# A change to a kernel

A Trainium2 kernel in raw Bass. Each change is traced through the code before it is run; then its result is given, and at the end why.

## The inputs

From the reference program:

~~~python
D_MODEL = 1024
BATCH = 1
SEQ = 512
DEPTH = 1
CONV_WIDTH = D_MODEL
CONV_TAPS = 3
POOL_WIDTH = D_MODEL
POOL_WINDOWS = (2, 4, 8, 16)
N_POOL_GROUPS = len(POOL_WINDOWS)
POOL_GROUP = POOL_WIDTH // N_POOL_GROUPS
N_BRANCHES = 2
IN_COLS = 3 * CONV_WIDTH + POOL_WIDTH + N_BRANCHES * D_MODEL
PEER_HEADS = 8
N_KEYS = 128
N_EXPERTS = N_KEYS * N_KEYS
PEER_TOPK = 16
QUERY_DIM = 256
HALF_QUERY = QUERY_DIM // 2
TOKEN_CHUNK = 128
EPS = 1e-6
kernel_name = "hybrid_shortconv_pool_peer_block"
_drawn_inputs = setup_inputs
def setup_inputs(seed: int = 0) -> dict:
    key = jax.random.key(seed)
    ks = jax.random.split(key, 18)
    f32 = jnp.float32
    L, D = DEPTH, D_MODEL
    nrm = lambda k, shape, sc: (jax.random.normal(k, shape, f32) * sc)
    return {
        "x": jax.random.normal(ks[0], (BATCH, SEQ, D), f32),
        "norm_mix_g": 1.0 + nrm(ks[1], (L, D), 0.02),
        "w_in": nrm(ks[2], (L, D, IN_COLS), D ** -0.5),
        "conv_w": nrm(ks[3], (L, CONV_TAPS, CONV_WIDTH), CONV_TAPS ** -0.5),
        "w_conv_out": nrm(ks[4], (L, CONV_WIDTH, D), CONV_WIDTH ** -0.5),
        "pool_w": nrm(ks[5], (L, N_POOL_GROUPS, POOL_GROUP, POOL_GROUP), POOL_GROUP ** -0.5),
        "pool_scale": 1.0 + nrm(ks[6], (L, POOL_WIDTH), 0.02),
        "w_pool_out": nrm(ks[7], (L, POOL_WIDTH, D), POOL_WIDTH ** -0.5),
        "w_out": nrm(ks[8], (L, D, D), D ** -0.5),
        "norm_ffn_g": 1.0 + nrm(ks[9], (L, D), 0.02),
        "w_query": nrm(ks[10], (L, D, PEER_HEADS * QUERY_DIM), D ** -0.5),
        "sub_keys": nrm(ks[11], (L, PEER_HEADS, 2, N_KEYS, HALF_QUERY), HALF_QUERY ** -0.5),
        "expert_u": nrm(ks[12], (L, N_EXPERTS, D), D ** -0.5),
        "expert_v": nrm(ks[13], (L, N_EXPERTS, D), 0.5),
        "norm_final_g": 1.0 + nrm(ks[14], (D,), 0.02),
    }
def setup_inputs(seed=0):
    import zlib
    import numpy as np
    out = dict(_drawn_inputs(seed))
    spreads = {}
    factors = {}
    for name, (base, spread) in spreads.items():
        noise = np.random.default_rng([zlib.crc32(name.encode()), seed]).standard_normal(out[name].shape)
        drawn = base * np.exp(spread * noise) if base else spread * noise
        out[name] = __import__('jax').numpy.asarray(drawn.astype(out[name].dtype))
    for name, factor in factors.items():
        out[name] = (out[name] * factor).astype(out[name].dtype)
    return out
~~~

## The kernel

This version passes the check below. Parts that the changes do not touch are left out, as marked.

~~~python
from contextlib import ExitStack
import numpy as np
import concourse.bass as bass
import concourse.mybir as mybir
F32, F32R, U32 = mybir.dt.float32, mybir.dt.float32r, mybir.dt.uint32
BF16 = mybir.dt.bfloat16
ALU, ACT, AX = mybir.AluOpType, mybir.ActivationFunctionType, mybir.AxisListType
P = 128
T = 512
D = 1024
NB = D // P
TAPS = 3
WINDOWS = (2, 4, 8, 16)
PAD = max(WINDOWS)
HEADS = 8
TOPK = 16
KEYS = 128
HALVES = 2 * HEADS
CHUNKS = T // P
# ... lines 20 to 24 left out
SLOTS = 4
# ... lines 26 to 30 left out
AT_OUT = AT_GATE + 4 * NB
AT_QUERY = AT_OUT + NB
AT_U = AT_QUERY + HALVES
AT_V = AT_U + KEYS
# ... lines 35 to 42 stand in the diff
CANDS = WIDE + (TOPK - TOP_A) * LOW_B
PAIRS_OF_HEADS = HEADS // 2
TOPK_STEPS = CHUNKS * PAIRS_OF_HEADS - 4
ONEHOT_AT = TOPK_STEPS + 3
ROUND = 2
TOKENS_PER_ROUND = 64
ROUNDS = DT // TOKENS_PER_ROUND
PLAIN_AT = ONEHOT_AT + ROUND * ROUNDS
U_STEPS = KEYS // SLOTS
TOKENS_PER_GROUP = 4
GROUPS_PER_ROUND = TOKENS_PER_ROUND // TOKENS_PER_GROUP
# ... lines 54 to 65 stand in the diff
N_PIECES = DT // PIECE
BLOCK = 4
E2_BLOCK = BLOCK * SLOTS
G_FIRST = (2 * SLOTS - 1, SLOTS)
USES_GATE = NB
USES_OUT = USES_GATE + NB
USES_QUERY = USES_OUT + NB // SLOTS
USES_U = USES_QUERY + HALVES // SLOTS
USES_V = USES_U + U_STEPS
COL_G_MIX, COL_G_FFN, COL_SCALE, COL_CONV = 0, 8, 16, 24
# ... lines 76 to 82 stand in the diff
        return ((first, first + E2_BLOCK),)
    if first + E2_BLOCK <= 0:
        return ((first + KEYS, first + KEYS + E2_BLOCK),)
    return ((first + KEYS, KEYS), (0, first + E2_BLOCK))
def g_pieces(block, m):
    first = G_FIRST[min(block, 2) - 1]
# ... lines 89 to 94 stand in the diff
    def __init__(self, nc, at):
        self.nc, self.at = nc, at
    def __call__(self, name, shape, dtype=F32):
        size = (2 if dtype == BF16 else 4) * int(np.prod(shape[1:]))
        tensor = self.nc.alloc_sbuf_tensor_at(name, shape, dtype, offset=self.at)
        self.at += -(-size // ALIGN) * ALIGN
        return tensor
class Chain:
    def __init__(self, engine, sem):
        self.engine, self.sem, self.count, self.base = engine, sem, 0, 0
    def enter(self, i, per_pass):
        self.start, self.per_pass, self.count = self.base + self.count, per_pass, 0
# ... lines 107 to 109 left out
        self.base, self.count = self.start + passes * self.per_pass, 0
    def did(self, instruction):
        instruction.then_inc(self.sem, 1)
        self.count += 1
    def wait(self):
        self.engine.wait_ge(self.sem, self.base + self.count)
    def hold(self, carrier):
# ... lines 117 to 123 stand in the diff
        h_at = fixed.at
        h_t = fixed("h_t", [P, NB, T])
        w_raw = fixed("w_raw", [P, SLOTS, D])
        w_hi = fixed("w_hi", [P, SLOTS, D], F32R)
        w_lo = fixed("w_lo", [P, SLOTS, D], F32R)
        xn_at = fixed.at
        xn_hi = fixed("xn_hi", [P, NB, T], F32R)
        xn_lo = fixed("xn_lo", [P, NB, T], F32R)
        scratch_at = fixed.at
# ... lines 133 to 138 left out
        ones = fixed("ones", [P, P])
        ident = fixed("ident", [P, P])
# ... lines 141 to 170 left out
        rest = MemoryMap(nc, peer.at)
        act_out = rest("act_out", [P, SLOTS, DT])
        gate_t = rest("gate_t", [P, DT])
        gate_rest = rest("gate_rest", [P, DT])
        best = rest("best", [P, CHUNKS, HEADS, TOPK])
        e1 = rest("e1", [P, CHUNKS, HEADS, TOPK])
        e2 = rest("e2", [P, CHUNKS, HEADS, TOPK])
        denom = rest("denom", [P, CHUNKS, HEADS])
        expert = rest("expert", [P, PAIRS], U32)
        xn_full = MemoryMap(nc, rest.at)("xn_full", [P, NB, T])
        rows = rest("rows", [P, ROW_SLOTS, D])
        x_tok = rest("x_tok", [P, D])
        dots = rest("dots", [P, PAIRS])
        after_topk = MemoryMap(nc, rest.at)
        masks_at = rest.at
# ... lines 186 to 188 left out
        top_i = rest("top_i", [P, 2, 2, 2, 2, TOPK], U32)
        less = rest("less", [P, 4, KEYS])
        cand = rest("cand", [P, 2, CANDS])
        cand_less = rest("cand_less", [P, 2, CANDS])
        pos = rest("pos", [P, 2, 2, 2, TOPK], U32)
        rank = rest("rank", [P, 2, 4, TOPK], BF16)
# ... lines 195 to 200 stand in the diff
        e1_b = in_scratch("e1_b", [P, DT], BF16)
        e2_b = in_scratch("e2_b", [P, DT], BF16)
        gate_b = in_scratch("gate_b", [P, GATE_PARTS, DT], BF16)
        assert in_scratch.at <= scratch_at + 4 * 2 * T
        masks = [region(f"masks{k}", [P, 1 + GATE_PARTS, MASKED // 2, KEYS, 2], BF16)
                 for k, region in enumerate((g_build, MemoryMap(nc, masks_at)))]
# ... lines 207 to 235 left out
        bank = [ctx.enter_context(nc.psum_tensor(f"bank{b}", [P, T], F32)) for b in range(8)]
        def sem(name):
            return ctx.enter_context(nc.semaphore(name))
# ... lines 239 to 255 left out
        xn_h = sem("xn_h")
        xn_l = sem("xn_l")
# ... lines 258 to 263 left out
        q_ready, scored, scores_ready = sem("q_ready"), sem("scored"), sem("scores_ready")
        act_ready = sem("act_ready")
# ... lines 266 to 283 left out
        x_turned, x_tok_ready = sem("x_turned"), sem("x_tok_ready")
        rows_loaded = [sem(f"rows_loaded{k}") for k in range(ROW_SLOTS)]
        wait_carried = sem("wait_carried")
        experts_ready = sem("experts_ready")
# ... lines 288 to 293 stand in the diff
        warmed = sem("warmed")
        held = sem("held")
        dve_step = sem("dve_step")
        block = ctx.enter_context(nc.Block())
        def load_x(engine, k):
            blocks = slice(k * NB // X_PARTS, (k + 1) * NB // X_PARTS)
            engine.dma_start(h_t[:, blocks, :], x_t[:, blocks, :]).then_inc(x_loaded[k], 16)
        @block.sync
        def _(sp):
            def load_raw(source, k, n, slot):
                if not isinstance(n, int) or n >= SLOTS:
                    sp.wait_ge(lo_done, n - SLOTS + 1)
                sp.dma_start(w_raw[:, slot, :], source[ds(k), :, :].rearrange("o p d -> (o p) d")
                             ).then_inc(raw_loaded[slot], 16)
# ... lines 308 to 327 left out
            def load_g(block, piece):
                at = 0
# ... lines 330 to 336 left out
            for piece in range(N_PIECES):
                e2 = KEYS - N_PIECES + piece
                load_raw(u_d, e2, AT_U + e2, e2 % SLOTS)
                load_g(0, piece)
            def load_v_group(g):
                e2 = SLOTS * (g - KEPT_STEPS) % KEYS
                for b in range(SLOTS):
                    load_raw(v_d, e2 + b, SLOTS * g + (AT_V + b), b)
                    if b % 2 == 1 and g >= KEPT_STEPS:
                        sp.wait_ge(af_ready, b + 1 if g == KEPT_STEPS else SLOTS * (g - 1) + b + 1)
                        sp.wait_ge(act_stored[b // 2], 16 * (g - KEPT_STEPS + 1))
# ... lines 348 to 366 left out
            sp.wait_ge(out_ready, 2 * CHUNKS - 1)
            sp.dma_start(out_d[:, CHUNKS - 1, T:], out_sb[:, CHUNKS - 1, T:]).then_inc(out_stored, 16)
            sp.wait_ge(out_stored, 16 * 2 * CHUNKS)
        @block.gpsimd
        def _(pool):
            pool.memset(ones[:], 1.0).then_inc(consts, 1)
            pool.memset(z_pad[:, 0:TAPS - 1], 0.0).then_inc(consts, 1)
            pool.memset(p_pad[:, 0:PAD], 0.0).then_inc(consts, 1)
            pool.memset(ident[:], 0.0).then_inc(consts, 1)
            pool.iota(iota_place[:], pattern=[[1, TOPK], [0, TOPK]], base=0, channel_multiplier=0,
                      allow_small_or_imprecise_dtypes=True).then_inc(consts, 1)
            pool.iota(iota_key[:], pattern=[[1, KEYS], [0, 2]], base=0, channel_multiplier=0,
                      allow_small_or_imprecise_dtypes=True).then_inc(consts, 1)
# ... lines 380 to 404 stand in the diff
                act.activation(warm[:, count - 1:count], ones[:, 0:1], ACT.Sqrt).then_inc(warmed, 1)
            def root(count):
                act.wait_ge(var_ready, count)
                act.activation(stat[:, 1, :], stat[:, 0, :], ACT.Sqrt).then_inc(root_ready, 1)
            def split_weight(n, slot, times):
                act.wait_ge(raw_loaded[slot], 16 * times)
                if not isinstance(n, int) or n >= SLOTS:
                    act.wait_ge(job_done, n - SLOTS + 1)
                act.activation(w_hi[:, slot, :], w_raw[:, slot, :], ACT.Copy).then_inc(hi_done, 1)
# ... lines 414 to 421 left out
            for j in range(NB):
# ... lines 423 to 426 left out
                if j == 0:
                    act.wait_ge(half_loaded, 16)
                    act.activation(w_hi[:, 0, 0:HALF], w_raw[:, 0, 0:HALF], ACT.Copy).then_inc(half_hi, 1)
                if j == 1:
                    act.wait_ge(raw_loaded[0], 16)
                    act.activation(w_hi[:, 0, HALF:], w_raw[:, 0, HALF:], ACT.Copy).then_inc(hi_done, 1)
# ... lines 433 to 441 left out
            act.activation(row_stat[:], bank[5][:], ACT.Copy).then_inc(spread_copied, 1)
            def norm_block(j):
                act.wait_ge(xn_f, j + 1)
                act.activation(xn_hi[:, j, :], scratch[:, j % 2, :], ACT.Copy).then_inc(xn_h, 1)
# ... lines 446 to 449 left out
            def u_high(i):
                act.wait_ge(uf_ready, i + 1)
                act.activation(u_hi[:, ds(i), :].rearrange("p o t -> p (o t)"), u_f[:], ACT.Copy).then_inc(uh_ready, 1)
# ... lines 453 to 481 left out
            with act.Fori(0, NB) as i:
# ... lines 483 to 489 left out
                act.activation(merged_hi[:, ds(i), :], scratch[:, 0, :], ACT.Copy).then_inc(gh_ready, 1)
# ... lines 491 to 498 left out
            def copy_scores(i, b):
                act.wait_ge(scored, SLOTS * i + (b + 1))
                act.activation(scores[:, :, ds(SLOTS * i + b), :].rearrange("p c o n -> p c (o n)"),
                               bank[4 + b][:].rearrange("p (c n) -> p c n", c=CHUNKS),
                               ACT.Copy).then_inc(scores_ready, 1)
            def query_tile(i, b):
                act.wait_ge(job_done, SLOTS * i + (AT_QUERY + b + 1))
                act.activation(q_sb[:, b, :], bank[b][:], ACT.Copy).then_inc(q_ready, 1)
# ... lines 507 to 513 left out
            act.activation(row_stat[:], bank[6][:], ACT.Copy).then_inc(spread_copied, 1)
# ... lines 515 to 523 left out
            for j in range(NB):
# ... lines 525 to 527 left out
                else:
                    act.wait_ge(job_done, AT_QUERY + HALVES)
                act.activation(xn_hi[:, j, :], xn_full[:, j, :], ACT.Copy).then_inc(xn_h, 1)
            query_tile(HALVES // SLOTS - 1, SLOTS - 1)
            copy_scores(HALVES // SLOTS - 1, SLOTS - 1)
            for k in range(2):
                act.wait_ge(x_turned, k + 1)
                act.activation(x_tok[:, k * T:(k + 1) * T], bank[4 + k][:], ACT.Copy).then_inc(x_tok_ready, 1)
            def gelu_tile(step, b):
                act.wait_ge(job_done, SLOTS * step + (AT_U + b + 1))
                stored = not isinstance(step, int) or step < U_STEPS - KEPT_STEPS
                to = act_out[:, b, :]
                if not isinstance(step, int) or 0 < step < U_STEPS - KEPT_STEPS:
                    act.wait_ge(act_stored[b // 2], 16 * step)
                elif step == U_STEPS - 1:
# ... lines 543 to 549 stand in the diff
                    act.dma_start(act_dram[ds(SLOTS // 2 * step + b // 2), :, :].rearrange("o p t -> (o p) t"),
                                  act_out[:, b - 1:b + 1, :].rearrange("p b t -> p (b t)")
                                  ).then_inc(act_stored[b // 2], 16)
            def copy_g(s, q):
# ... lines 554 to 557 left out
                act.activation(g_sb[:, k, :, t:t + TOKENS_PER_GROUP].rearrange("p e t -> p t e"),
                               bank[4 + q % SLOTS][:].rearrange("p (t e) -> p t e", e=KEYS),
                               ACT.Copy).then_inc(g_copied, 1)
            def store_g(s, k):
                act.wait_ge(g_copied, GROUPS_PER_ROUND * s + (SLOTS + 8 * (k + 1)))
                act.dma_start(g_dram[:, ds(2 * s + k), :, :].rearrange("p o e t -> p (o e) t"),
                              g_sb[:, k, :, :]).then_inc(g_stored[k], 16)
            def g_round(s):
                for b in range(ROUND * SLOTS):
                    gelu_tile(ROUND * s + (ONEHOT_AT + b // SLOTS), b % SLOTS)
                    for q in (2 * b, 2 * b + 1):
# ... lines 569 to 576 stand in the diff
            for b in range(SLOTS // 2):
                gelu_tile(TOPK_STEPS, b)
            act.wait_ge(shifted, 1)
            for c in range(CHUNKS):
# ... lines 581 to 588 left out
            for k, turned_to in enumerate((e1_b[:], e2_b[:], gate_t[:])):
                act.wait_ge(turned, k + 1)
                act.activation(turned_to, bank[4 + k][:, 0:DT], ACT.Copy).then_inc(turned_copied, 1)
            act.activation(gate_b[:, 0, :], bank[6][:, 0:DT], ACT.Copy).then_inc(turned_copied, 1)
            act.wait_ge(turned_copied, 4)
            act.sem_inc(g_copied, SLOTS)
# ... lines 595 to 602 stand in the diff
                    gelu_tile(step, b)
            def split_a(m, b):
                act.wait_ge(af_ready, m + 1)
                act.activation(a_hi[:, b, :], a_f[:, b % 2, :], ACT.Copy).then_inc(ah_ready, 1)
            for b in range(SLOTS):
                gelu_tile(U_STEPS - 1, b)
                split_a(b, b)
            def v_group(g):
# ... lines 611 to 624 stand in the diff
            with act.Fori(gelu_dots_at + 1, U_STEPS) as g:
                v_group(g)
            load_root_table(3)
            def row_squares(c, half):
                act.activation(scratch[:, half, :], final_sum(c, half), ACT.Square,
                               accum_out=row_sum[:, c, half:half + 1]).then_inc(row_squared, 1)
            for c in range(CHUNKS):
                for half in range(2):
                    if c == 0:
                        act.wait_ge(v_rows_used, PAIRS)
# ... lines 635 to 641 left out
            act.wait_ge(row_factor, CHUNKS)
            act.activation(out_sb[:, CHUNKS - 1, 0:T], out_tok[:, 0:T], ACT.Copy,
                           scale=row_norm[:, 4, CHUNKS - 1:CHUNKS]).then_inc(last_ready, 1)
            act.wait_ge(last_ready, 1)
            act.dma_start(out_d[:, CHUNKS - 1, 0:T], out_sb[:, CHUNKS - 1, 0:T]).then_inc(out_stored, 16)
        @block.tensor
        def _(pe):
            def k_block(tensor, slot, k):
                return tensor[:, slot, k * P:(k + 1) * P]
            def tile_product(n, b, uses, act_hi, act_lo, parts=None, base=0, tokens=slice(0, T), used=None,
# ... lines 652 to 657 left out
                for k in range(NB):
# ... lines 659 to 667 left out
                    last = pe.matmul(out, lo, x_hi, start=False, stop=k == NB - 1)
                    if used is not None and k < NB - 1:
                        last.then_inc(used, 1)
                last.then_inc(job_done, 1)
            def sum_squares(to, source, j):
                for c in range(CHUNKS):
                    last = pe.matmul(bank[to][:, c * NB + j:c * NB + j + 1], source[:, c * P:(c + 1) * P],
                                     ones[:, 0:1], start=True, stop=True)
                last.then_inc(summed, 1)
            def spread_inverse(to, count):
                pe.wait_ge(diag_ready, count)
                pe.matmul(bank[to][:], ones[:], row_stat[:], start=True, stop=True).then_inc(spread, 1)
# ... lines 680 to 693 left out
            for g in range(N_POOL):
# ... lines 695 to 697 left out
                for jo in range(2):
                    to = bank[4 + 2 * (g % 2) + jo]
                    for ki in range(2):
# ... lines 701 to 704 left out
                        last = pe.matmul(to[:], lo, x_hi, start=False, stop=ki == 1)
                last.then_inc(job_done, 1)
# ... lines 707 to 716 left out
            def score(i, b):
                pe.wait_ge(q_ready, SLOTS * i + (b + 1))
                for c in range(CHUNKS):
                    last = pe.matmul(bank[4 + b][:, c * KEYS:(c + 1) * KEYS], q_sb[:, b, c * P:(c + 1) * P],
                                     keys_t[:, ds(SLOTS * i + b), :].rearrange("p o n -> p (o n)"),
                                     start=True, stop=True)
                last.then_inc(scored, 1)
# ... lines 724 to 750 left out
            pe.wait_ge(scores_ready, SLOTS * last_group + 2)
            for k in range(2):
                for j in range(4 * k, 4 * k + 4):
                    last = pe.transpose(bank[4 + k][:, (j - 4 * k) * P:(j - 4 * k + 1) * P], xn_full[:, j, 0:GT],
                                        ident[:])
                last.then_inc(x_turned, 1)
# ... lines 757 to 764 stand in the diff
            for b in range(SLOTS // 2):
                u_tile(ONEHOT_AT - 1, b)
            pe.wait_ge(x_tok_ready, 2)
            pe.wait_ge(gates_ready, 1)
            for k, tensor in enumerate((e1, e2, best)):
                for c in range(1, CHUNKS):
                    last = pe.transpose(bank[4 + k][:, (c - 1) * P:c * P],
                                        tensor[:, c, :, :].rearrange("p h r -> p (h r)"), ident[:])
                last.then_inc(turned, 1)
# ... lines 774 to 776 left out
            with pe.Fori(0, ROUNDS) as s:
                for b in range(ROUND * SLOTS):
                    u_tile(ROUND * s + (ONEHOT_AT + b // SLOTS), b % SLOTS)
                    for q in (2 * b, 2 * b + 1):
# ... lines 781 to 784 left out
                        for t in range(TOKENS_PER_GROUP):
                            pair, lane = divmod(TOKENS_PER_GROUP * (q % 4) + t, 2)
                            for k in range(GATE_PARTS):
                                last = pe.matmul(bank[4 + q % SLOTS][:, t * KEYS:(t + 1) * KEYS],
                                                 held[:, 0, pair, :, lane], held[:, 1 + k, pair, :, lane],
                                                 start=k == 0, stop=k == GATE_PARTS - 1)
                        last.then_inc(onehots_used, 1)
# ... lines 792 to 804 left out
            def v_tile(g, b, first=False):
                v_ready(g, b)
                for c in range(1, CHUNKS):
                    for half in range(2):
                        if first and V_BANK[c] < SLOTS:
                            pe.wait_ge(bank_free[V_BANK[c] + half], USES_V + 1)
                        last = v_half(c, half, b, first=first)
                last.then_inc(job_done, 1)
            def residual(c, half):
                for k in range(SLOTS):
                    last = pe.matmul(bank[V_BANK[c] + half][:, k * P:(k + 1) * P],
# ... lines 816 to 834 left out
            for c in range(1, CHUNKS):
                for half in range(2):
                    for b in range(SLOTS - FINAL_TILES, SLOTS):
                        last = v_half(c, half, b, final=b == SLOTS - 1)
                    last.then_inc(acc_done, 1)
        @block.vector
        def _(dve):
# ... lines 842 to 897 left out
            for j in range(2, NB):
                dve.wait_ge(squared, j + 1)
                chain.wait()
                add = dve.tensor_tensor(squares[:, 0, :], squares[:, 0, :], squares[:, j, :], ALU.add)
# ... lines 902 to 1066 left out
            def search(c, i, at, splits):
                keep, v = at
                rows_of = [(k, k // 2, k % 2) for k in range(4)]
                row = lambda k: scores[:, c, 4 * i + k, :]
                top = lambda u: best[:, c, 2 * i + u, :]
                index = lambda half, u: top_i[:, keep, half, v, u, :]
# ... lines 1073 to 1109 left out
            def decode(c, heads, keep, split):
# ... lines 1111 to 1119 left out
                chain.wait()
# ... lines 1121 to 1123 left out
                chain.wait()
                chain.did(dve.scalar_tensor_tensor(rank[:, 1, :, :], low_b, 0.0, high_b, ALU.add, ALU.add))
                chain.wait()
# ... lines 1127 to 1131 left out
                chain.wait()
# ... lines 1133 to 1135 left out
                for count in (8, 4, 2):
                    chain.wait()
                    low, high = (found[:, :, at:at + count, :] for at in (0, count))
                    chain.did(dve.tensor_tensor(low, low, high, ALU.add))
                chain.wait()
# ... lines 1141 to 1150 left out
            for j in range(NB):
                dve.scalar_tensor_tensor(xn_full[:, j, :], h_t[:, j, :], params[:, COL_G_FFN + j:COL_G_FFN + j + 1],
                                         row_stat[:], ALU.mult, ALU.mult).then_inc(xn_f, 1)
                if j == 1 or j == 5:
                    q_split(0, 2 + j // 4)
            def last_x():
                for j in range(NB):
                    dve.wait_ge(xn_h, NB + j + 1)
                    dve.tensor_tensor(xn_lo[:, j, :], xn_full[:, j, :], xn_hi[:, j, :].bitcast(F32), ALU.subtract
                                      ).then_inc(xn_l, 1)
            def of(split, step):
                return [lambda b=b: split(step, b) for b in range(SLOTS)]
            def dot(r, slot, times):
# ... lines 1164 to 1172 stand in the diff
            dve.wait_ge(scores_ready, 2 * SLOTS)
            search(0, 1, (0, 1), of(q_split, 2))
            decode(0, 0, 0, none)
            search(1, 0, (1, 0), [none] * SLOTS)
            dve.wait_ge(scores_ready, 3 * SLOTS)
            a, b, c, d = of(q_split, 3)
            search(0, 2, (0, 0), [a, lambda: (b(), last_x()), c, d])
            dve.wait_ge(scores_ready, HALVES)
# ... lines 1181 to 1183 left out
            chain.wait()
# ... lines 1185 to 1188 left out
            for n in range(1, TOPK_STEPS):
                chunk, i = 1 + n // PAIRS_OF_HEADS, n % PAIRS_OF_HEADS
                at = (1 - n // 2 % 2, n % 2)
                a, b, c, d = of(u_split, n)
                if n % 2 == 0:
                    search(chunk, i, at, [a, b, c, d])
                    if n == 2:
                        dve.wait_ge(x_tok_ready, 2)
                    u_dots(rows_done, DOTS_TOPK)
                    rows_done += DOTS_TOPK
                else:
# ... lines 1200 to 1205 stand in the diff
            dve.tensor_tensor(best[:], best[:], over_ranks(denom), ALU.subtract).then_inc(shifted, 1)
            def before_masks(n):
                first = rows_done + sum(DOTS_BEFORE[:n])
                u_split(TOPK_STEPS + n // SLOTS, n % SLOTS)
                u_dots(first, DOTS_BEFORE[n])
            for b in range(SLOTS - 1):
                before_masks(b)
            dve.wait_ge(exp_ready, CHUNKS)
            chain.did(dve.tensor_reduce(denom[:], best[:], AX.X, ALU.add))
            chain.wait()
            chain.did(dve.reciprocal(denom[:], denom[:]))
            chain.wait()
            dve.tensor_tensor(best[:], best[:], over_ranks(denom), ALU.mult).then_inc(gates_ready, 1)
            before_masks(SLOTS - 1)
            def mask_keys(n, tokens, buffer):
                shape = [P, MASKED // 2, KEYS, 2]
                keys = iota_key[:].unsqueeze(1).broadcast_to(shape)
                at = lambda tensor: tensor[:, tokens].rearrange("p (s x) -> p s x", x=2).unsqueeze(2).broadcast_to(shape)
                dve.tensor_tensor(masks[buffer][:, GATE_PARTS], keys, at(e2_b), ALU.is_equal).then_inc(keys_masked, 1)
                dve.tensor_tensor(masks[buffer][:, 0], keys, at(e1_b), ALU.is_equal)
            def mask_gates(n, tokens, buffer):
                shape = [P, MASKED // 2, KEYS, 2]
                dve.wait_ge(keys_masked, n + 1)
                for k in range(GATE_PARTS):
# ... lines 1230 to 1238 stand in the diff
                            dve.wait_ge(onehots_used, SLOTS * n)
                            mask_keys(n, tokens, n % 2)
                        else:
                            mask_gates(n, tokens, n % 2)
# ... lines 1243 to 1248 left out
            chain.wait()
            chain.did(dve.tensor_copy(gate_b[:, 1, :], gate_rest[:]))
            chain.wait()
            chain.did(dve.tensor_tensor(gate_b[:, 2, :], gate_rest[:], gate_b[:, 1, :], ALU.subtract))
            chain.wait()
# ... lines 1254 to 1267 left out
            def mask_a(g, b):
                m = SLOTS * g + b
                if g < KEPT_STEPS:
                    dve.wait_ge(act_ready, SLOTS * (U_STEPS - KEPT_STEPS + g) + b + 1)
                    source = kept_at(g, b)
                else:
                    dve.wait_ge(act_loaded[b // 2], 16 * (g - KEPT_STEPS + 1))
                    source = act_in[:, b, :]
                if b == 0 and g % BLOCK == 0:
                    block = g // BLOCK
                    dve.wait_ge(g_loaded[block % 2], 16 * N_PIECES * sum(
# ... lines 1279 to 1281 left out
                dve.tensor_tensor(a_f[:, b % 2, :].rearrange("p (c t) -> p c t", t=PIECE),
                                  source.rearrange("p (c t) -> p c t", t=PIECE),
                                  g_in[g // BLOCK % 2][:, :, g % BLOCK * SLOTS + b, :], ALU.mult).then_inc(af_ready, 1)
# ... lines 1285 to 1292 left out
            def v_row(r, slot, times):
                dve.wait_ge(rows_loaded[slot], 16 * times)
                if r > 0:
                    dve.wait_ge(v_rows_used, r)
                dve.scalar_tensor_tensor(out_tok[:], rows[:, slot, :], dots[:, ds(r)], out_tok[:], ALU.mult, ALU.add
                                         ).then_inc(v_rows_used, 1)
            def v_split(g, b):
# ... lines 1300 to 1306 stand in the diff
                v_split(m // SLOTS, m % SLOTS)
                if m < SLOTS + dots_left:
                    u_dots(ROWS_V + m - SLOTS, 1)
                if m == first_row - 1:
                    dve.wait_ge(tok_opened, 2)
                    dve.wait_ge(dots_gelu, 1)
# ... lines 1313 to 1319 stand in the diff
            def gained(out, c, half, factor):
                return dve.scalar_tensor_tensor(out, final_sum(c, half), factor, gain[:, half * T:(half + 1) * T],
                                                ALU.mult, ALU.mult)
            for c in range(CHUNKS):
# ... lines 1324 to 1332 left out
                chain.wait()
                dve.wait_ge(row_total, c + 1)
                chain.did(dve.scalar_tensor_tensor(n, y, total, y, ALU.mult, ALU.mult))
                chain.wait()
                dve.tensor_scalar(factor, n, -3.0 * D, y, ALU.add, ALU.mult).then_inc(row_factor, 1)
# ... lines 1338 to 1344 left out
def kernel(x, norm_mix_g, w_in, conv_w, w_conv_out, pool_w, pool_scale, w_pool_out, w_out, norm_ffn_g,
# ... lines 1346 to 1354 left out
    arrays = {
# ... lines 1356 to 1367 left out
        "gain": np.broadcast_to(a["norm_final_g"], (P, D)),
    }
    arrays = {k: np.ascontiguousarray(v) for k, v in arrays.items()}
    nc = bacc.Bacc("TRN2", target_bir_lowering=False, num_devices=1)
    aps = [nc.dram_tensor(k, v.shape, F32, kind="ExternalInput").ap() for k, v in arrays.items()]
# ... lines 1373 to 1378 stand in the diff
~~~

## The check

Each version is built for the chip and then run in the instruction-level simulator with its race detector on. The run must end, and the outputs must be finite and agree with the reference within bounds. A version can fail by a data race, a semaphore race, a deadlock, NaN or inf, wrong values, a read of memory that it has not written, or a refusal by the build. The simulator fills memory that was never written with NaN and refuses most reads of bytes that still belong to an earlier tile.

## Change 1, to the kernel above

~~~diff
--- before.py
+++ after.py
@@ -35,8 +35,14 @@
 N_TILES = AT_V + KEYS
 GT = P
 DT = T - GT
-DENSE = slice(GT, T)
 PAIRS = HEADS * TOPK
+EXTRA = 16
+SHARED = 8
+EXTRA_GROUPS = EXTRA // SHARED
+SPREAD = P // SHARED
+DU = DT - EXTRA
+DENSE = slice(GT, T - EXTRA)
+U_ROWS = PAIRS + EXTRA
 ROW_SLOTS = 4
 TOP_A, LOW_B = 4, 4
 WIDE = TOP_A * TOPK
@@ -54,12 +60,16 @@
 MASKED = 16
 MASKS_PER_ROUND = TOKENS_PER_ROUND // MASKED
 GATE_PARTS = 3
-DOTS_TOPK = 3
+DOTS_TOPK = 2
 DOTS_BEFORE = (1, 1, 1, 1, 1, 1, 1, 2, 1, 1, 1, 1)
 DOTS_ROUND = (1, 1, 1, 1, 1, 1, 1, 2)
-DOTS_PLAIN = (2, 2, 1, 2)
+DOTS_PLAIN = (2, 2, 2, 2)
 ROWS_V = (DOTS_TOPK * (TOPK_STEPS // 2 - 1) + sum(DOTS_BEFORE) + ROUNDS * sum(DOTS_ROUND)
           + (U_STEPS - 1 - PLAIN_AT) * sum(DOTS_PLAIN))
+EXTRA_FIRST = DOTS_TOPK * (TOPK_STEPS // 2 - 1) + sum(DOTS_BEFORE)
+EXTRA_END = EXTRA_FIRST + EXTRA
+EXTRA_SHOWN = EXTRA_FIRST - sum(DOTS_BEFORE) + ROW_SLOTS
+assert EXTRA_END <= EXTRA_FIRST + 2 * sum(DOTS_ROUND) and EXTRA == MASKED
 KEPT_STEPS = 5
 assert U_STEPS - KEPT_STEPS >= PLAIN_AT and KEPT_STEPS == 5
 PIECE = 32
@@ -76,7 +86,7 @@
 COL_INV = COL_CONV + TAPS * NB
 N_PARAMS = COL_INV + PAD
 V_BANK = (6, 4, 0, 2)
-FINAL_TILES = 2
+FINAL_TILES = 3
 def g_spans(block):
     first = SLOTS * (BLOCK * block - KEPT_STEPS)
     if first >= 0:
@@ -89,6 +99,10 @@
     tiles = E2_BLOCK - first
     done = lambda n: -(-N_PIECES * n // tiles) if n > 0 else 0
     return range(done(m - first), done(m - first + 1))
+def u_row(q):
+    if EXTRA_FIRST <= q < EXTRA_END:
+        return True, q - EXTRA_FIRST
+    return False, q if q < EXTRA_FIRST else q - EXTRA
 def ds(i, n=1):
     return bass.ds(i, n)
 class MemoryMap:
@@ -117,7 +131,7 @@
         self.wait()
         self.engine.sem_inc(carrier, 1)
 def build(nc, x_t, params_d, w_in_d, pool_d, gate_d, w_out_d, query_d, keys_d, u_d, v_d, u_rows, gain_d, out_d,
-          act_dram, g_dram):
+          act_dram, g_dram, index_dram, extra_dram):
     ctx = ExitStack()
     with ctx:
         fixed = MemoryMap(nc, -(-nc.sbuf_base // ALIGN) * ALIGN)
@@ -195,6 +209,15 @@
         parts = rest("parts", [P, 4, 4, TOPK], U32)
         top_b = rest("top_b", [P, 8 * TOPK, 2], BF16)
         found = rest("found", [P, 8, TOPK, TOPK], BF16)
+        small = MemoryMap(nc, masks_at + 2 * (1 + GATE_PARTS) * MASKED * KEYS)
+        expert_last = small("expert_last", [P, PAIRS], U32)
+        expert_extra = small("expert_extra", [P, EXTRA], U32)
+        dots_extra = small("dots_extra", [P, EXTRA])
+        extra_t = small("extra_t", [P, EXTRA])
+        assert small.at <= nc.sbuf_usable_end and small.at >= max(rest.at, after_topk.at)
+        beside_xn = MemoryMap(nc, xn_at)
+        x_extra = [beside_xn(f"x_extra{h}", [P, NB, T])[:, :, 0:GT] for h in range(EXTRA_GROUPS)]
+        assert beside_xn.at <= scratch_at
         assert max(rest.at, after_topk.at) <= nc.sbuf_usable_end and gate_loop.at <= nc.sbuf_usable_end
         g_build = MemoryMap(nc, fixed.at)
         in_scratch = MemoryMap(nc, scratch_at)
@@ -288,6 +311,10 @@
         v_rows_used = sem("v_rows_used")
         rows_used = sem("rows_used")
         dots_gelu = sem("dots_gelu")
+        extra_turned, x_extra_ready = sem("extra_turned"), sem("x_extra_ready")
+        last_ready_index, index_stored, index_loaded = sem("last_ready_index"), sem("index_stored"), sem("index_loaded")
+        extra_gelu, extra_stored, extra_loaded = sem("extra_gelu"), sem("extra_stored"), sem("extra_loaded")
+        ones_set, extra_laid = sem("ones_set"), sem("extra_laid")
         var_ready, root_ready = sem("var_ready"), sem("root_ready")
         diag_ready = sem("diag_ready")
         spread, spread_copied = sem("spread"), sem("spread_copied")
@@ -380,25 +407,38 @@
             pool.wait_ge(consts, 6)
             pool.affine_select(out=ident[:], in_=ident[:], compare_op=ALU.not_equal, fill=1.0, base=0,
                                pattern=[[-1, P]], channel_multiplier=1).then_inc(consts, 1)
-            def gather(table, r, slot):
+            def gather(table, index, slot):
                 pool.indirect_dma_start(out=rows[:, slot, :], out_offset=None,
                                         in_=table.rearrange("a p d -> (a p) d"),
-                                        in_offset=bass.IndirectOffsetOnAxis(ap=expert[:, r:r + 1], axis=0)
+                                        in_offset=bass.IndirectOffsetOnAxis(ap=index, axis=0)
                                         ).then_inc(rows_loaded[slot], 16)
             pool.wait_ge(experts_ready, 1)
             pool.wait_ge(x_turned, 2)
-            for r in range(PAIRS):
-                if r >= ROW_SLOTS:
-                    pool.wait_ge(rows_used, r - ROW_SLOTS + 1)
+            pool.wait_ge(extra_turned, 2 * EXTRA_GROUPS)
+            for q in range(U_ROWS):
+                if q == EXTRA_SHOWN:
+                    pool.wait_ge(last_ready_index, 1)
+                    pool.dma_start(index_dram, expert_last[P - EXTRA:, :]).then_inc(index_stored, 16)
+                if q == EXTRA_SHOWN + ROW_SLOTS:
+                    pool.wait_ge(index_stored, 16)
+                    for h in range(EXTRA_GROUPS):
+                        pool.dma_start(expert_extra[:, h * SHARED:(h + 1) * SHARED],
+                                       index_dram[h * SHARED:(h + 1) * SHARED, :].rearrange(
+                                           "t (q j) -> (t q) j", j=SHARED)).then_inc(index_loaded, 16)
+                if q == EXTRA_FIRST:
+                    pool.wait_ge(index_loaded, 16 * EXTRA_GROUPS)
+                if q >= ROW_SLOTS:
+                    pool.wait_ge(rows_used, q - ROW_SLOTS + 1)
                 pool.sem_inc(wait_carried, 1)
-                gather(u_rows, r, r % ROW_SLOTS)
+                kind, r = u_row(q)
+                gather(u_rows, (expert_extra if kind else expert)[:, r:r + 1], q % ROW_SLOTS)
             for r in range(PAIRS):
                 if r < ROW_SLOTS:
-                    pool.wait_ge(rows_used, PAIRS - ROW_SLOTS + r + 1)
+                    pool.wait_ge(rows_used, U_ROWS - ROW_SLOTS + r + 1)
                 else:
                     pool.wait_ge(v_rows_used, r - ROW_SLOTS + 1)
                 pool.sem_inc(wait_carried, 1)
-                gather(v_d, r, r % ROW_SLOTS)
+                gather(v_d, expert[:, r:r + 1], r % ROW_SLOTS)
         @block.scalar
         def _(act):
             def load_root_table(count):
@@ -543,7 +583,10 @@
                     act.wait_ge(act_stored[b // 2], 16 * (U_STEPS - KEPT_STEPS))
                 elif not stored:
                     to = kept_at(step - (U_STEPS - KEPT_STEPS), b)
-                act.activation(to, bank[b][:, DENSE], ACT.Gelu).then_inc(act_ready, 1)
+                if not stored and step < U_STEPS - 1:
+                    act.activation(to[:, DU:], ones[:, 0:EXTRA], ACT.Copy).then_inc(ones_set, 1)
+                    act.wait_ge(ones_set, SLOTS * (step - (U_STEPS - KEPT_STEPS)) + b + 2)
+                act.activation(to[:, 0:DU], bank[b][:, DENSE], ACT.Gelu).then_inc(act_ready, 1)
                 split_weight(SLOTS * step + (AT_U + SLOTS + b), b, step + (AT_U // SLOTS + 2))
                 if stored and b % 2 == 1:
                     act.wait_ge(act_ready, SLOTS * step + (b + 1))
@@ -569,8 +612,26 @@
                         copy_g(s, q)
                     if b % SLOTS == SLOTS - 1:
                         store_g(s, b // SLOTS)
+            def lay_extra(h):
+                tokens = xn_full[:, :, T - EXTRA + h * SHARED:T - EXTRA + (h + 1) * SHARED]
+                act.activation(x_extra[h].rearrange("p j (t q) -> p j t q", q=SPREAD),
+                               tokens.unsqueeze(3).broadcast_to([P, NB, SHARED, SPREAD]), ACT.Copy
+                               ).then_inc(extra_laid, 1)
+            def copy_extra(h):
+                for k in range(2):
+                    act.wait_ge(extra_turned, 2 * h + k + 1)
+                    act.activation(x_extra[h][:, SLOTS * k:SLOTS * (k + 1), :],
+                                   bank[6 - 2 * h + k][:].rearrange("p (j d) -> p j d", d=P), ACT.Copy
+                                   ).then_inc(x_extra_ready, 1)
+            for h in range(EXTRA_GROUPS):
+                lay_extra(h)
+            act.activation(act_out[:, :, DU:], ones[:, 0:SLOTS * EXTRA].rearrange("p (b t) -> p b t", b=SLOTS), ACT.Copy
+                           ).then_inc(ones_set, 1)
+            act.wait_ge(ones_set, 1)
             for b in range(SLOTS):
                 gelu_tile(0, b)
+                if b < EXTRA_GROUPS:
+                    copy_extra(b)
             with act.Fori(1, TOPK_STEPS) as step:
                 for b in range(SLOTS):
                     gelu_tile(step, b)
@@ -595,8 +656,19 @@
             for b in range(SLOTS // 2, SLOTS):
                 gelu_tile(TOPK_STEPS + 2, b)
             g_round(0)
-            with act.Fori(1, ROUNDS - 1) as s:
+            with act.Fori(1, ROUNDS - 3) as s:
                 g_round(s)
+            act.wait_ge(rows_used, EXTRA_END)
+            act.activation(dots_extra[:], dots_extra[:], ACT.Gelu).then_inc(extra_gelu, 1)
+            act.wait_ge(extra_gelu, 1)
+            for h in range(EXTRA_GROUPS):
+                act.dma_start(extra_dram[h * SHARED:(h + 1) * SHARED, :].rearrange("t (q j) -> (t q) j", j=SHARED),
+                              dots_extra[:, h * SHARED:(h + 1) * SHARED]).then_inc(extra_stored, 16)
+            g_round(ROUNDS - 3)
+            act.wait_ge(extra_stored, 16 * EXTRA_GROUPS)
+            act.dma_start(extra_t[:], extra_dram.rearrange("t p -> p t"), allow_slow_non_contiguous=True
+                          ).then_inc(extra_loaded, 16)
+            g_round(ROUNDS - 2)
             g_round(ROUNDS - 1)
             for step in range(PLAIN_AT, U_STEPS - 1):
                 for b in range(SLOTS):
@@ -611,14 +683,14 @@
                 for b in range(SLOTS):
                     split_weight(SLOTS * g + (AT_V + b), b, g + (AT_V // SLOTS + 1))
                     split_a(SLOTS * g + b, b)
-            gelu_dots_at = (SLOTS + PAIRS - ROWS_V) // SLOTS
+            gelu_dots_at = (SLOTS + U_ROWS - ROWS_V) // SLOTS
             for g in range(1, gelu_dots_at + 1):
                 v_group(g)
             for half in range(2):
                 act.wait_ge(h_turned, half + 1)
                 act.activation(out_tok[:, half * T:(half + 1) * T], bank[V_BANK[0] + half][:], ACT.Copy
                                ).then_inc(tok_opened, 1)
-            act.wait_ge(rows_used, PAIRS)
+            act.wait_ge(rows_used, U_ROWS)
             act.activation(dots[:], dots[:], ACT.Gelu).then_inc(dots_gelu, 1)
             act.wait_ge(gain_loaded, 16)
             act.activation(gain[:], gain[:], ACT.Copy, scale=-0.5 / D).then_inc(gain_scaled, 1)
@@ -757,8 +829,21 @@
             score(last_group, SLOTS - 1)
             def u_tile(step, b, parts=None):
                 tile_product(SLOTS * step + (AT_U + b), b, step + (USES_U + 1), xn_hi, xn_lo, parts, NB, tokens=DENSE)
+            def turn_extra(h):
+                pe.wait_ge(extra_laid, h + 1)
+                for k in range(2):
+                    for j in range(SLOTS * k, SLOTS * (k + 1)):
+                        last = pe.transpose(bank[6 - 2 * h + k][:, (j - SLOTS * k) * P:(j - SLOTS * k + 1) * P],
+                                            x_extra[h][:, j, :], ident[:])
+                    last.then_inc(extra_turned, 1)
             for b in range(SLOTS):
                 u_tile(0, b, xn_l if b == 0 else None)
+                if b < EXTRA_GROUPS:
+                    if b == 0:
+                        pe.wait_ge(scores_ready, HALVES)
+                    else:
+                        pe.wait_ge(x_tok_ready, 2)
+                    turn_extra(b)
             with pe.Fori(1, ONEHOT_AT - 1) as step:
                 for b in range(SLOTS):
                     u_tile(step, b)
@@ -1164,9 +1249,17 @@
                 dve.wait_ge(rows_loaded[slot], 16 * times)
                 dve.scalar_tensor_tensor(rows[:, slot, :], rows[:, slot, :], 1.0, x_tok[:], ALU.mult, ALU.mult,
                                          accum_out=dots[:, ds(r)]).then_inc(rows_used, 1)
+            def dot_extra(r, slot, times):
+                dve.wait_ge(rows_loaded[slot], 16 * times)
+                row = rows[:, slot, :].rearrange("p (j d) -> p j d", d=P)
+                dve.scalar_tensor_tensor(row, row, 1.0, x_extra[r // SHARED], ALU.mult, ALU.mult,
+                                         accum_out=dots_extra[:, r:r + 1]).then_inc(rows_used, 1)
             def u_dots(first, count):
-                for r in range(first, first + count):
-                    dot(r, r % ROW_SLOTS, r // ROW_SLOTS + 1)
+                for q in range(first, first + count):
+                    kind, r = u_row(q)
+                    if q == EXTRA_FIRST:
+                        dve.wait_ge(x_extra_ready, 2 * EXTRA_GROUPS)
+                    (dot_extra if kind else dot)(r, q % ROW_SLOTS, q // ROW_SLOTS + 1)
             none = lambda: None
             dve.wait_ge(scores_ready, SLOTS)
             search(0, 0, (0, 0), of(q_split, 1))
@@ -1200,6 +1293,9 @@
                     search(chunk, i, at, [a, b, c, none])
                     decode(chunk, 2 * (i - 1), at[0], d)
             chain.wait()
+            dve.scalar_tensor_tensor(expert_last[:], e2[:, CHUNKS - 1, :, :].rearrange("p h r -> p (h r)"), float(KEYS),
+                                     e1[:, CHUNKS - 1, :, :].rearrange("p h r -> p (h r)"), ALU.mult, ALU.add
+                                     ).then_inc(last_ready_index, 1)
             over_ranks = lambda tensor: tensor[:].unsqueeze(3).broadcast_to([P, CHUNKS, HEADS, TOPK])
             chain.did(dve.tensor_copy(denom[:].unsqueeze(3), best[:, :, :, 0:1]))
             chain.wait()
@@ -1230,9 +1326,24 @@
                     gates = gate_b[:, k, tokens].rearrange("p (s x) -> p s x", x=2).unsqueeze(2).broadcast_to(shape)
                     last = dve.tensor_tensor(masks[buffer][:, 1 + k], masks[buffer][:, GATE_PARTS], gates, ALU.mult)
                 last.then_inc(masks_ready, 1)
+            def extra_gates():
+                last = slice(DT - EXTRA, DT)
+                dve.wait_ge(extra_loaded, 16)
+                chain.did(dve.tensor_tensor(gate_t[:, last], gate_t[:, last], extra_t[:], ALU.mult))
+                chain.wait()
+                chain.did(dve.tensor_copy(gate_b[:, 0, last], gate_t[:, last]))
+                chain.wait()
+                chain.did(dve.tensor_tensor(gate_rest[:, last], gate_t[:, last], gate_b[:, 0, last], ALU.subtract))
+                chain.wait()
+                chain.did(dve.tensor_copy(gate_b[:, 1, last], gate_rest[:, last]))
+                chain.wait()
+                chain.did(dve.tensor_tensor(gate_b[:, 2, last], gate_rest[:, last], gate_b[:, 1, last], ALU.subtract))
+                chain.wait()
             def dve_round(s):
                 for b in range(ROUND * SLOTS):
                     n = MASKS_PER_ROUND * s + b // 2 + 1
+                    if n == DT // MASKED - 1 and b % 2 == 0:
+                        extra_gates()
                     if n < DT // MASKED:
                         tokens = slice(MASKED * n, MASKED * (n + 1))
                         if b % 2 == 0:
@@ -1300,7 +1411,7 @@
                 mask_a(g, b)
                 split_weight(SLOTS * g + (AT_V + b), b)
                 mask_lo(SLOTS * g + b, b)
-            dots_left = PAIRS - ROWS_V
+            dots_left = U_ROWS - ROWS_V
             first_row = SLOTS + dots_left + 2
             v_done = 0
             for m in range(SLOTS, KEYS):
@@ -1313,7 +1424,7 @@
                     chain.did(dve.tensor_tensor(dots[:], dots[:], flat(best), ALU.mult))
                     chain.wait()
                 while m >= first_row and v_done < min(PAIRS, -(-PAIRS * (m - first_row + 1) // (KEYS - 1 - first_row))):
-                    v_row(v_done, v_done % ROW_SLOTS, (PAIRS + v_done) // ROW_SLOTS + 1)
+                    v_row(v_done, v_done % ROW_SLOTS, (U_ROWS + v_done) // ROW_SLOTS + 1)
                     v_done += 1
             assert v_done == PAIRS
             dve.wait_ge(gain_scaled, 1)
@@ -1373,6 +1484,8 @@
     out = nc.dram_tensor("out", (P, CHUNKS, D), F32, kind="ExternalOutput").ap()
     act_dram = nc.dram_tensor("act_dram", (KEYS // 2, P, 2 * DT), F32, kind="Internal").ap()
     g_dram = nc.dram_tensor("g_dram", (P, N_PIECES, KEYS, PIECE), F32, kind="Internal").ap()
-    build(nc, *aps, out, act_dram, g_dram)
+    index_dram = nc.dram_tensor("index_dram", (EXTRA, PAIRS), mybir.dt.uint32, kind="Internal").ap()
+    extra_dram = nc.dram_tensor("extra_dram", (EXTRA, PAIRS), F32, kind="Internal").ap()
+    build(nc, *aps, out, act_dram, g_dram, index_dram, extra_dram)
     got = run_bass_kernel_spmd(nc, [arrays], core_ids=[0]).results[0]["out"]
     return np.ascontiguousarray(got.transpose(1, 0, 2)).reshape(1, T, D)
~~~

### Trace

1. Hunks in order.
- Constants: `DU`=368, `DENSE`=128:496, `U_ROWS`=144; dot counts; `EXTRA_FIRST`, `EXTRA_END`, `EXTRA_SHOWN`; `FINAL_TILES` 3; `u_row`.
- `build`: two more DRAM tensors.
- SBUF: `expert_last`, `expert_extra`, `dots_extra`, `extra_t` above `masks_at`; `x_extra[0..1]` placed from `xn_at`. New semaphores.
- Pool: 144 u-row gathers plus an index round trip through `index_dram`.
- ACT: ones in columns 368:384 of the activation tiles, `lay_extra`, `copy_extra`, rounds peeled, round trip through `extra_dram`, `gelu_dots_at`.
- PE: `turn_extra` into banks 6,7 and 4,5.
- DVE: `dot_extra`, `expert_last`, `extra_gates`, v-row offsets.

2. Counts. Top-k dots are 2*(12//2-1)=10 and `DOTS_BEFORE` sums to 13, so `EXTRA_FIRST`=23, `EXTRA_END`=39, `EXTRA_SHOWN`=14. Rounds give 6*9=54 and the plain steps 4*8=32, so `ROWS_V`=109. `dots_left`=35, `first_row`=41, `gelu_dots_at`=39//4=9. The assert 39 <= 23+18=41 holds. Row q=23 gives (True,0), q=38 gives (True,15), q=39 gives (False,23), q=143 gives (False,127). All 128 columns of `dots` get written. The last extra dot falls in DVE round 1.

3. Pool circular waits. At q=14 the queue waits for `last_ready_index`. DVE's top-k dots are only rows 0..9, whose gathers precede q=14, and `expert_last` follows those dots. No cycle. At q=18 `index_stored` is awaited; gathers up to 17 are issued and the index store needs no further DVE step. At q=23 `index_loaded` reaches 32, the full count of both loads. The two loads share one semaphore, but only the full total is awaited, which the Trainium skill's DMA page accepts.

4. Layout. `expert_last[112:]` is chunk 3, tokens 496..511. The load puts row h*8+t, pair q*8+j at partition t*16+q, column h*8+j. `lay_extra` repeats token t in columns t*16+q, and the transpose moves those columns to partitions. `dot_extra` with r=h*8+j uses `x_extra[r // 8]`. They agree. The store inverts the map, and `t p -> p t` gives [pair, token], the layout of `gate_t`.

5. ACT rounds. `Fori(1, 3)` runs 1 and 2, then 3, 4, 5 explicitly. The wait `rows_used >= 39` needs only DVE round 1, before ACT round 3. DVE reaches `extra_gates` at n=23, s=5, b=4, and ACT issues `extra_t` before round 4. No circular wait appears. `ones_set`: the first write gives 1; step 27, b=0 increments to 2 and waits for 0+0+2=2; step 30, b=3 waits for 12+3+2=17 and has 17. Step 31 is excluded and falls under the `act_out` store wait. Widths: 384-368=16, equal to `EXTRA`.

6. Banks. `turn_extra(0)` writes banks 6,7 after `scores_ready >= HALVES`, so the last score copies are done. `turn_extra(1)` writes 4,5 after `x_tok_ready >= 2`. Each group is drained by `copy_extra`, which waits 2h+k+1. Later transposes into 4,5,6 wait for `gates_ready`, which depends on ACT's exponentials, queued after these copies.

7. `rows` and `xn_full` both start at one `rest.at`. `lay_extra` reads `xn_full`; could a gather overwrite it? Pool waits `extra_turned >= 4`, and PE waited `extra_laid` before that. Closed.

8. `x_extra` placement. Each [P,8,512] fp32 tensor takes 16384 bytes, so `x_extra[0]` is the bytes of `xn_hi[:, :, 0:128]` and `x_extra[1]` those of `xn_lo[:, :, 0:128]`. Does PE still need them? `u_tile` reads tokens 128:496 only, and query tiles finished before ACT passed `job_done >= AT_QUERY + HALVES`. PE is closed.

9. Does DVE still need them? `last_x` runs for each j: `dve.wait_ge(xn_h, NB + j + 1)`, then `dve.tensor_tensor(xn_lo[:, j, :], xn_full[:, j, :], xn_hi[:, j, :].bitcast(F32), ALU.subtract)`. It reads all 512 tokens of `xn_hi` and writes all 512 of `xn_lo`, tokens 0:128 included; the change leaves this untouched. Its completion is signalled by `xn_l` = 1..8 for this pass plus the base 8, i.e. 9..16.

10. What does ACT wait for before `lay_extra(0)`? Its queue runs: `xn_hi` copies (xn_h up to 16), `query_tile(3,3)`, `copy_scores(3,3)`, two `x_tok` copies on `x_turned`, then `lay_extra(0)` and `lay_extra(1)`. `lay_extra` has no wait. The candidate indirect edges are `job_done >= AT_QUERY + 16`, `scored >= 16` and `x_turned >= 2`. The first is already met before `last_x` can start, since ACT's `xn_hi` copies required it. `x_turned` is raised after PE's wait `scores_ready >= 14` and transposes of `xn_full`. `score(3,3)` waits `q_ready`, from ACT. None waits on `xn_l`.

11. Could weight splitting give the edge? `last_x` sits between splits b and c of `of(q_split, 3)`. Since `last_x` needs all 16 query tiles, those splits must be for the u tiles, else the passing kernel would hang. If the left-out tail of `query_tile` splits u tile 3, its load needs `lo_done >= AT_U + 3 - SLOTS + 1`, that is AT_U, which query tile 15's split satisfies before `last_x`. No edge from `last_x` comes that way. The PE lines 724 to 750 are left out, but the first printed consumer of `xn_l` is `u_tile(0, b, xn_l if b == 0 else None)`, after the last score.

12. The first ACT wait that covers `last_x` is in `gelu_tile(0, 0)`: `act.wait_ge(job_done, ... AT_U + b + 1)`. It stands after both `lay_extra` calls. PE's wait inside `u_tile(0,0)` precedes `turn_extra(0)` but orders PE, not ACT's earlier write. So ACT's write of `xn_hi` tokens 0:128 is unordered against DVE's read, and its write of `xn_lo` tokens 0:128 against DVE's write. The engines run independently, so nothing else orders them. If DVE is late, `xn_lo` values replace the laid tokens of group 1 as well.

13. `act_out[:, :, DU:]` is now written before `gelu_tile(0)`'s wait too; whether earlier readers of those bytes are finished depends on left-out lines. `extra_gates` waits for `extra_loaded` and orders its own chain with `chain.wait()`. These do not alter the finding.

14. Ranking: the ACT/DVE overlap on `xn_hi` and `xn_lo` comes first, before any gather or dot, and the missing edge exists on every schedule. Counts, layouts and the round trips hold. The forecast is a data race between `lay_extra` and `last_x`; the residual doubt is an unseen PE wait on `xn_l` ahead of the last scores.

Verdict before the run: it fails with a data race (chance of passing: 17 in 100).

### Result

The version failed with a data race.

~~~text
RaceCondition: Single-core race (core 0)
WRITE(x_extra0_114) without proper synchronization with prior op READ(xn_hi_53) which is DVE instruction #456, but this WRITE is only synchronized with DVE instructions through #384.
Prior Instruction I-7508 : DVE TensorTensor wait:S[xn_h]>=9 out=[dt.float32r@xn_lo_54_set:[[4096, 128], [1, 512]]] in=[dt.float32@xn_full_94_set:[[4096, 128], [1, 512]], dt.float32@xn_hi_53_set:[[4096, 128], [1, 512]]] op=AluOpType.subtract  update:S[xn_l]++1
Current Instruction I-2820 : ACT Activation out=[dt.float32@x_extra0_114_set:[[4096, 128], [512, 8], [1, 128]]] in=[dt.float32@xn_full_94_set+496:[[4096, 128], [512, 8], [1, 8], [0, 16]], 0, 1, 0] func=ActivationFunctionType.Copy  update:S[extra_laid]++1
~~~

## Trying a fix

Steps 9 to 12 found this: ACT's I-2820 writes `x_extra0` over `xn_hi` bytes that `last_x`'s I-7508 reads; ordering reaches DVE #384, not #456. ACT must wait for `xn_l` at `2 * NB` before the first `lay_extra`; that also covers `x_extra[1]` over `xn_lo`.

~~~diff
--- before.py
+++ after.py
@@ -624,4 +624,5 @@
                                    bank[6 - 2 * h + k][:].rearrange("p (j d) -> p j d", d=P), ACT.Copy
                                    ).then_inc(x_extra_ready, 1)
+            act.wait_ge(xn_l, 2 * NB)
             for h in range(EXTRA_GROUPS):
                 lay_extra(h)
~~~

Sixteen counts of `xn_l` mean that all eight `last_x` subtractions have finished, so both overlays become ordered. No new cycle is likely: `gelu_tile(0, 0)` already needs `u_tile(0, 0)`, which consumes the same parts, and PE reaches `turn_extra` only after that tile. The remaining risk is a second fault behind this one, in the round trips, the `FINAL_TILES` change or left-out lines. Chance of passing: 72 in 100.

The patched version passed the check.

The pass bears out the missing order. The patch cures the fault: all of `last_x` now precedes both overlays. It gives up the overlap of `lay_extra` with those subtractions. That 16 is the full count rests on eight earlier increments in left-out lines, which the base `NB` in `u_tile` supports. Limiting `last_x` to `DENSE` would be another place, untested. The patched version was not run on a chip.

## Why change 1 failed

The deciding rule is that a second name for the same bytes carries no order of its own: the new write must be ordered, directly or through another engine, after the last access to those bytes under the old name. The skill's overview says engines are parallel unless a semaphore orders them, so a chip is exposed.

Before the change, no printed ACT line wrote these bytes between `last_x` and the u tiles. PE, the next printed user of `xn_hi` and `xn_lo`, is given `xn_l` to wait on in `u_tile(0, 0)` and reads only the `DENSE` tokens.

The reported read would only spoil `xn_lo` tokens 0:128, which `DENSE` skips. The companion write of `xn_lo` could replace laid tokens in `x_extra[1]` and spoil the extra dots of eight tokens (not run).

The trace in hindsight. The forecast of the trace was right, and steps 8 to 12 decided it. The message reports the `xn_hi` read of the pair; the `xn_lo` overlap named beside it is not reported there, though `xn_lo` is printed as the output of I-7508.

Step 10's "already met before `last_x` can start" rests on the left-out branch above the `else:` that leads to `act.wait_ge(job_done, AT_QUERY + HALVES)`; the message shows the first subtraction waiting for `xn_h` 9, the count of the first of these copies. Only the copies under that `else:` are shown to need the count, so the step's sentence is not established for the first subtractions. Its conclusion that no edge covers `last_x` stands, as the message confirms. Step 11 also infers the unseen `q_split` body.

The failing run settles step 14's doubt about an earlier PE wait on `xn_l`: ACT was ordered only through DVE #384. The early `act_out` write doubted in step 13 stands in the patched version too, and the check accepts it.

To carry over. When a change lays a new tensor over bytes of an old one, list every engine that still reads or writes the old name, including columns later users skip, and for each find a wait, direct or through another engine, or an explicit drain or barrier, that puts its last access to those bytes ahead of the first new write to them.
